# A change to a kernel

A Trainium2 kernel in Tile for eight cores. Each change is traced through the code before it is run; then its result is given, and at the end why.

## The inputs

From the reference program:

~~~python
D_MODEL = 1024
BATCH = 1
SEQ = 1024
DEPTH = 1
CHUNK = 64
Q_BLOCK = 128
PLE_DIM = 256
DEEPNORM_ALPHA = (2 * DEPTH) ** 0.25
DEEPNORM_BETA = (8 * DEPTH) ** -0.25
LN_EPS = 1e-5
RMS_EPS = 1e-6
MIX_WIDTH = D_MODEL
HEAD_DIM = 64
POOL_WIDTH = MIX_WIDTH // 4
POOL_GROUPS = 4
POOL_GROUP_DIM = POOL_WIDTH // POOL_GROUPS
POOL_WINDOWS = (2, 4, 8, 16)
SSD_WIDTH = 3 * MIX_WIDTH // 8
SSD_HEADS = SSD_WIDTH // HEAD_DIM
SSD_GROUPS = 2
SSD_STATE = 128
SSD_CONV = 4
SSD_XBC_WIDTH = SSD_WIDTH + 2 * SSD_GROUPS * SSD_STATE
SB_WIDTH = MIX_WIDTH - POOL_WIDTH - SSD_WIDTH
SB_HEADS = SB_WIDTH // HEAD_DIM
COL_POOL = 0
COL_Z = COL_POOL + POOL_WIDTH
COL_XBC = COL_Z + SSD_WIDTH
COL_DT = COL_XBC + SSD_XBC_WIDTH
COL_Q = COL_DT + SSD_HEADS
COL_K = COL_Q + SB_WIDTH
COL_V = COL_K + SB_WIDTH
IN_COLS = COL_V + SB_WIDTH
D_FF = ((8 * D_MODEL // 3 + 255) // 256) * 256
FFN_CONV = 3
kernel_name = 'hybrid_pool_ssd_stickbreak_deepnorm_trunk'
~~~

The reference program's inputs, by name, type and shape, before any split over the cores:

~~~text
x: bfloat16 [1, 1024, 1024]
p: bfloat16 [1, 1, 1024, 256]
w_in: bfloat16 [1, 1024, 2694]
pool_w: bfloat16 [1, 4, 64, 64]
pool_scale: bfloat16 [1, 256]
ssd_conv_w: bfloat16 [1, 4, 896]
ssd_conv_b: bfloat16 [1, 896]
ssd_dt_bias: bfloat16 [1, 6]
ssd_a_log: bfloat16 [1, 6]
ssd_d: bfloat16 [1, 6]
ssd_norm_w: bfloat16 [1, 384]
w_out: bfloat16 [1, 1024, 1024]
ln1_g: bfloat16 [1, 1024]
ln1_b: bfloat16 [1, 1024]
ffn_w_up: bfloat16 [1, 1024, 5632]
ffn_conv_w: bfloat16 [1, 3, 5632]
ffn_conv_b: bfloat16 [1, 5632]
ffn_w_down: bfloat16 [1, 2816, 1024]
ln2_g: bfloat16 [1, 1024]
ln2_b: bfloat16 [1, 1024]
ple_w_gate: bfloat16 [1, 1024, 1024]
ple_w_proj: bfloat16 [1, 256, 1024]
~~~

## The kernel

This version passes the check below. Parts that the changes do not touch are left out, as marked.

~~~python
from contextlib import ExitStack
import concourse.bass as bass
import concourse.tile as tile
from concourse import mybir
from concourse.libnrt import CoreAddress, get_dma_mask_from_physical, logical_to_physical_core_id
BF = mybir.dt.bfloat16
F32 = mybir.dt.float32
ACT = mybir.ActivationFunctionType
OP = mybir.AluOpType
GROUPS = [list(range(8))]
ALPHA = 2.0 ** 0.25
NEG = -1.0e30
DEP = mybir.DependencyInfo(mybir.DependencyClass.Sync, mybir.DependencyReason.DATA)
def input_shard_spec():
    return {}
def kernel(tc, ins, outs):
    nc = tc.nc
    es = ExitStack()
    ds = bass.ds
    pid_s = nc.sync.partition_id()
    pid_v = nc.vector.partition_id()
    pid_a = nc.scalar.partition_id()
    cst = es.enter_context(tc.sbuf_pool(name="cst", bufs=1))
    wts = es.enter_context(tc.sbuf_pool(name="wts", bufs=1))
    def exchange(out_ap, in_ap, repeat=None, rearrange=None, stream=None):
        with tc.collective(replica_groups=GROUPS, shared_outs=[out_ap], sems=1, stream=stream) as cc:
            inc = cc.remote_dma_broadcast_einops(
                out_ap, in_ap, remote_sem=cc.sems[0], repeat=repeat, rearrange=rearrange)
            cc.wait_inc(cc.sems[0], inc, acquire=[out_ap])
    def after(inst, *earlier):
        for e in earlier:
            tc.add_manual_dep(inst.ins, e.ins.name, DEP, reason="load order")
    pre = []
    def load(out, in_, *gates, depth=4, small=False):
        d = nc.sync.dma_start(out=out, in_=in_)
        after(d, *gates)
        if len(pre) >= depth:
            after(d, pre[-depth])
        if not small:
            pre.append(d)
        return d
    x = ins["x"][0]
    win = ins["w_in"][0].rearrange("(k p) c -> p k c", p=128)
    xkv = cst.tile([128, 1024], BF, name="xkv")
    xtok = cst.tile([128, 1024], BF, name="xtok")
    xhal = cst.tile([32, 1024], BF, name="xhal")
    ms = ExitStack()
    ET = mybir.EngineType
# ... lines 49 to 53 left out
    wxa = wip.tile([128, 8, 512], BF, name="wxa")
    wxb = wip.tile([128, 8, 384], BF, name="wxb")
    wdt = wip.tile([128, 8, 6], BF, name="wdt")
    wk = wip.tile([128, 8, 384], BF, name="wk")
    wv = wip.tile([128, 8, 384], BF, name="wv")
    wq = wip.tile([128, 8, 384], BF, name="wq")
    wp = wip.tile([128, 8, 256], BF, name="wp")
    prmc = cst.tile([28, 128], BF, name="prmc")
    prm = cst.tile([21, 128], BF, name="prm")
    cbr = mxp.tile([128, 896], BF, name="cbr")
    nc.vector.memset(cbr[:], 0.0)
    hp = cst.tile([128, 3, 6], BF, name="hp")
    pwb = cst.tile([128, 2, 128], BF, name="pwb")
    rows = lambda h: h[:].flatten().rearrange("(t p) -> t p", p=128)
    mhalf = cst.tile([128, 2], F32, name="mhalf")
    nc.vector.memset(mhalf[:], -0.5)
    warm = cst.tile([128, 2], F32, name="warm")
    nc.scalar.activation(warm[:], mhalf[:], ACT.Softplus)
    nc.scalar.dma_start(out=xhal[0:16, :], in_=x[ds((pid_a * 64 + 1008) % 1024, 16), :])
    nc.scalar.dma_start(out=xhal[16:32, :], in_=x[ds(pid_a * 64 + 496, 16), :])
    nc.scalar.dma_start(out=prmc[:], in_=rows(ins["ssd_conv_w"]))
    nc.scalar.dma_start(out=cbr[0:1, :], in_=ins["ssd_conv_b"][0:1, :])
# ... lines 76 to 78 left out
    nc.sync.dma_start(out=wxa[:, 0:4, :], in_=win[:, 0:4, 640:1152])
    nc.sync.dma_start(out=xtok[0:64, :], in_=x[ds(pid_s * 64, 64), :])
    nc.sync.dma_start(out=xtok[64:128, :], in_=x[ds(pid_s * 64 + 512, 64), :])
    nc.sync.dma_start(out=wxa[:, 4:8, :], in_=win[:, 4:8, 640:1152])
    nc.sync.dma_start(out=xkv[:], in_=x[ds(pid_s * 128, 128), :])
    for h in range(0, 8, 4):
        nc.sync.dma_start(out=wk[:, h:h + 4, :], in_=win[:, h:h + 4, 1926:2310])
# ... lines 86 to 93 left out
    wrm = cst.tile([128, 512], BF, name="wrm")
    nc.vector.memset(wrm[:], 0.0)
    ident = cst.tile([128, 128], BF, name="ident")
    nc.gpsimd.memset(ident[:], 1.0)
    nc.gpsimd.affine_select(out=ident[:], in_=ident[:], compare_op=OP.is_equal, fill=0.0,
                            base=0, pattern=[[-1, 128]], channel_multiplier=1)
    nones = cst.tile([128, 128], BF, name="nones")
    nc.vector.memset(nones[:], -1.0)
    onesb = cst.tile([128, 128], BF, name="onesb")
    nc.vector.memset(onesb[:], 1.0)
    ones = cst.tile([128, 128], F32, name="ones")
    nc.vector.memset(ones[:], 1.0)
    fsc = cst.tile([128, 24], F32, name="fsc")
# ... lines 107 to 111 left out
    zr = cst.tile([128, 2], BF, name="zr")
    nc.vector.memset(zr[:], 0.0)
    hrow = cst.tile([128, 128], BF, name="hrow")
    nc.vector.memset(hrow[:], 0.5)
    blk = cst.tile([128, 2], F32, name="blk")
# ... lines 117 to 119 left out
    nzt = cst.tile([128, 8], F32, name="nzt")
    nc.vector.memset(nzt[:], 1.0)
    nc.vector.memset(nzt[:, 0:1], 0.0)
    nz = cst.tile([128, 1], F32, name="nz")
    nc.vector.tensor_copy(nz[:], nzt[:, ds(pid_v, 1)])
    iz = cst.tile([128, 1], F32, name="iz")
    nc.vector.tensor_scalar(iz[:], nz[:], -1.0, 1.0, OP.mult, OP.add)
    qs = mxp.tile([128, 3, 128], BF, name="qs")
    hsend = mxp.tile([128, 8, 2, 48], BF, name="hsend")
    nc.vector.memset(hsend[:, 0, 0, :], 0.0)
    acc3 = mxp.tile([128, 768], BF, name="acc3")
    accv = acc3[:].rearrange("p (h c) -> p h c", c=128)
    nc.vector.memset(accv[:, :, 0:64], 0.0)
    m1 = cst.tile([128, 128], F32, name="m1")
    nc.gpsimd.affine_select(out=m1[:], in_=ones[:], compare_op=OP.is_gt, fill=0.0,
                            base=0, pattern=[[-1, 128]], channel_multiplier=1)
    nc.gpsimd.memset(m1[64:128, 0:64], 0.0)
    m2 = cst.tile([128, 128], F32, name="m2")
    nc.gpsimd.affine_select(out=m2[:], in_=ones[:], compare_op=OP.is_ge, fill=0.0,
                            base=0, pattern=[[1, 128]], channel_multiplier=-1)
    nc.gpsimd.memset(m2[0:64, 64:128], 0.0)
    m1b = cst.tile([128, 128], BF, name="m1b")
    nc.gpsimd.tensor_copy(m1b[:], m1[:])
    m2b = cst.tile([128, 128], BF, name="m2b")
    nc.gpsimd.tensor_copy(m2b[:], m2[:])
    wtab = cst.tile([128, 896], BF, name="wtab")
    nc.gpsimd.memset(wtab[:], 0.0)
    nc.gpsimd.affine_select(out=wtab[:], in_=wtab[:], compare_op=OP.is_gt, fill=NEG,
                            base=-384, pattern=[[1, 896]], channel_multiplier=-1)
    ntri = cst.tile([128, 128], BF, name="ntri")
    nc.gpsimd.memset(ntri[:], -1.0)
    nc.gpsimd.affine_select(out=ntri[:], in_=ntri[:], compare_op=OP.is_ge, fill=0.0,
                            base=0, pattern=[[-1, 128]], channel_multiplier=1)
    cnt = cst.tile([128, 2, 64], F32, name="cnt")
    nc.gpsimd.iota(cnt[:], pattern=[[0, 2], [1, 64]], base=1, channel_multiplier=0,
                   allow_small_or_imprecise_dtypes=True)
    nc.gpsimd.memset(pwb[:], 0.0)
    for g in range(4):
        o = 64 * (g % 2)
        nc.sync.dma_start(out=pwb[o:o + 64, g // 2, o:o + 64], in_=ins["pool_w"][0, g])
    kE = mxp.tile([128, 8, 384], BF, name="kE")
    vE = mxp.tile([128, 8, 384], BF, name="vE")
    srecv = mxp.tile([128, 8, 108], F32, name="srecv")
    hprev = mxp.tile([128, 8, 2, 48], BF, name="hprev")
    ce = ExitStack()
    cc = ce.enter_context(tc.collective(replica_groups=GROUPS, shared_outs=[kE[:], vE[:], srecv[:], hprev[:]], sems=4))
    psu = es.enter_context(tc.psum_pool(name="psu", bufs=2))
    psm = es.enter_context(tc.psum_pool(name="psm", bufs=3))
    pso = es.enter_context(tc.psum_pool(name="pso", bufs=1))
    def pt(shape, dt=F32, name="m"):
        return psm.tile(shape, dt, name=name, tag="m")
    def spin(n):
        w = psu.tile([128, 512], F32, name="spin", tag="u")
        for i in range(n):
            nc.tensor.matmul(w[:], lhsT=wrm[:, 0:128], rhs=wrm[:], start=True, stop=True)
    spin(8)
    xT = mxp.tile([128, 8, 2, 80], BF, name="xT")
    pab = [pt([128, 4, 2, 64], BF) for i in range(2)]
    for k in range(8):
        nc.tensor.transpose(pab[k // 4][:, k % 4, :, :].rearrange("p b t -> p (b t)"), xtok[:, k * 128:(k + 1) * 128], ident[:])
    p1 = pt([128, 8, 32], BF)
    for k in range(8):
        nc.tensor.transpose(p1[:, k, :], xhal[:, k * 128:(k + 1) * 128], ident[0:32, 0:32])
    xTm = mxp.tile([128, 8, 128], BF, name="xTm")
    for b in range(2):
# ... lines 185 to 189 left out
    u = mxp.tile([128, 7, 2, 67], BF, name="u")
    def project(t0, t1, eng, halves=((0, 8),), mid=None):
        pxb = pt([128, 3, 2, 67])
        for k0, k1 in halves:
            for t in range(t0, t1):
                wx = wxa[:, :, t * 128:(t + 1) * 128] if t < 4 else wxb[:, :, t * 128 - 512:t * 128 - 384]
                for k in range(k0, k1):
                    nc.tensor.matmul(pxb[:, t - t0, :, :], lhsT=wx[:, k, :], rhs=xT[:, k, :, 13:80],
                                     start=t == t0 and k == 0, stop=k == 7, skip_group_check=True)
            if mid is not None and k1 < 8:
                mid()
        eng(u[:, t0:t1, :, :], pxb[:, 0:t1 - t0, :, :])
    pcv = pt([128, 28], BF)
    project(0, 3, nc.scalar.copy, ((0, 4), (4, 8)), lambda: nc.tensor.transpose(pcv[:], prmc[:], ident[0:28, 0:28]))
    pcc = cst.tile([128, 28], F32, name="pcc")
    nc.vector.tensor_copy(pcc[:], pcv[:])
    dg = wip.tile([128, 28, 128], BF, name="dg", tag="dgz")
    diag = lambda e, j, t: e.tensor_scalar(dg[:, j * 7 + t, :], ident[:], pcc[:, j * 7 + t:j * 7 + t + 1], 0.5, OP.mult, OP.mult)
    for t in (3, 5, 6):
        for j in range(4):
# ... lines 210 to 212 left out
    xkT = mxp.tile([128, 8, 128], BF, name="xkT")
    pxk = [psu.tile([128, 4, 128], BF, name="pxk", tag="u") for i in range(2)]
    for k in range(8):
        nc.tensor.transpose(pxk[k // 4][:, k % 4, :], xkv[:, k * 128:(k + 1) * 128], ident[:])
    nc.vector.tensor_copy(xkT[:, 0:4, :], pxk[0][:])
    nc.scalar.copy(xkT[:, 4:8, :], pxk[1][:])
# ... lines 219 to 222 left out
    for j in range(4):
        diag(nc.vector, j, 4)
    pdt = pt([128, 6])
    for k in range(8):
        nc.tensor.matmul(pdt[:], lhsT=xTm[:, k, :], rhs=wdt[:, k, :], start=k == 0, stop=k == 7)
    dtr = mxp.tile([128, 6], F32, name="dtr")
    nc.vector.tensor_add(dtr[:], pdt[:], hp[:, 0, :])
    dt = mxp.tile([128, 6], F32, name="dt")
    nc.scalar.activation(dt[:], dtr[:], ACT.Softplus)
    ea_log = mxp.tile([128, 6], F32, name="ea_log")
    nc.scalar.activation(ea_log[:], hp[:, 1, :], ACT.Exp)
    def send(i, out_ap, in_ap, **kw):
        inc = cc.remote_dma_broadcast_einops(out_ap, in_ap, remote_sem=cc.sems[i], **kw)
        cc.wait_inc(cc.sems[i], inc, acquire=[out_ap])
    ks = mxp.tile([128, 384], BF, name="ks")
    vs = mxp.tile([128, 384], BF, name="vs")
    pk = pt([128, 3, 128])
    for k0 in range(0, 8, 4):
        for m in range(3):
            for k in range(k0, k0 + 4):
                nc.tensor.matmul(pk[:, m, :], lhsT=wk[:, k, m * 128:(m + 1) * 128], rhs=xkT[:, k, :],
                                 start=m == 0 and k == 0, stop=k == 7, skip_group_check=True)
    nc.vector.tensor_copy(ks[:].rearrange("p (m q) -> p m q", m=3), pk[:])
    send(0, kE[:], ks[:], repeat="R p f -> S p R f")
    adt = mxp.tile([128, 6], F32, name="adt")
    nc.vector.scalar_tensor_tensor(adt[:], dt[:], -1.0, ea_log[:], OP.mult, OP.mult)
    ahl = mxp.tile([128, 2, 6], BF, name="ahl")
    nc.vector.tensor_copy(ahl[:, 0, :], adt[:])
    nc.vector.tensor_sub(ahl[:, 1, :], adt[:], ahl[:, 0, :])
    a2hl = mxp.tile([128, 2, 2, 6], BF, name="a2hl")
    for b in range(2):
        nc.vector.tensor_scalar(a2hl[:, :, b, :], ahl[:], blk[:, b:b + 1], None, OP.mult)
    adtM = mxp.tile([128, 2, 6, 128], BF, name="adtM", tag="adtM")
    for g in range(2):
        for i in range(2):
            nc.gpsimd.tensor_tensor(adtM[:, i, 3 * g:3 * g + 3, :], m2b[:].unsqueeze(1).to_broadcast([128, 3, 128]),
                                    ahl[:, i, 3 * g:3 * g + 3].unsqueeze(2).to_broadcast([128, 3, 128]), OP.mult)
    th = mxp.tile([128, 7, 128], F32, name="th", tag="th")
    xa = mxp.tile([128, 7, 128], BF, name="xa")
    fl = lambda a: a.rearrange("p t c -> p (t c)")
    def conv(t0, t1):
        pc_ = psu.tile([128, 4, 128], F32, name="pconv", tag="u")
        for t in range(t0, t1):
            for j in range(4):
                nc.tensor.matmul(pc_[:, t - t0, :], lhsT=dg[:, j * 7 + t, :], rhs=u[:, t, :, j:j + 64],
                                 start=j == 0, stop=False)
            nc.tensor.matmul(pc_[:, t - t0, :], lhsT=cbr[:, t * 128:(t + 1) * 128], rhs=hrow[:], start=False, stop=True)
        nc.scalar.activation(th[:, t0:t1, :], pc_[:, 0:t1 - t0, :], ACT.Tanh)
        nc.vector.scalar_tensor_tensor(fl(xa[:, t0:t1, :]), fl(th[:, t0:t1, :]), 1.0, fl(pc_[:, 0:t1 - t0, :]),
                                       OP.add, OP.mult)
    conv(0, 4)
    project(4, 7, nc.scalar.copy)
    cmask = cst.tile([128, 4, 64], BF, name="cmask")
    for j in range(4):
        nc.vector.tensor_copy(cmask[:, j, :], wtab[:, ds(pid_v * 64 + (384 - 128 * j), 64)])
    inv = cst.tile([128, 2, 2, 64], F32, name="inv")
    for t in range(2):
        for hf in range(2):
            w = float((2, 4, 8, 16)[2 * t + hf])
            s = slice(64 * hf, 64 * hf + 64)
            nc.vector.tensor_scalar_min(cnt[s, t, :], cnt[s, t, :], w)
            nc.vector.memset(inv[s, t, :, :], 1.0 / w)
    icnt = cst.tile([128, 2, 64], F32, name="icnt")
    nc.vector.reciprocal(icnt[:], cnt[:])
    nc.vector.tensor_sub(icnt[:], icnt[:], inv[:, :, 0, :])
    nc.vector.scalar_tensor_tensor(inv[:, :, 0, :], icnt[:], iz[:], inv[:, :, 0, :], OP.mult, OP.add)
    pdd = pt([128, 4, 6])
    for i in range(2):
        nc.tensor.matmul(pdd[:, 0, :], lhsT=m1b[:], rhs=ahl[:, i, :], start=i == 0, stop=i == 1)
    for i in range(2):
        nc.tensor.matmul(pdd[:, 1, :], lhsT=m2b[:], rhs=ahl[:, i, :], start=i == 0, stop=i == 1)
    for i in range(2):
        nc.tensor.matmul(pdd[:, 2:4, :], lhsT=onesb[:], rhs=a2hl[:, i], start=i == 0, stop=i == 1)
    dec = mxp.tile([128, 4, 6], F32, name="dec")
# ... lines 297 to 299 left out
    dtd = mxp.tile([128, 6], F32, name="dtd")
    nc.vector.tensor_tensor(dtd[:], dt[:], dec[:, 0, :], OP.mult)
    E6 = mxp.tile([128, 6, 128], BF, name="E6")
    G6 = mxp.tile([128, 6, 128], BF, name="G6")
    def block_decays(g):
        pde = psu.tile([128, 3, 128], F32, name="pde", tag="u")
        for i in range(2):
            nc.tensor.matmul(pde[:], lhsT=m1b[:], rhs=adtM[:, i, 3 * g:3 * g + 3, :], start=i == 0, stop=i == 1)
        nc.scalar.activation(E6[:, 3 * g:3 * g + 3, :], pde[:], ACT.Exp)
    block_decays(0)
    conv(4, 7)
    for m in range(3):
        pq = pt([128, 128])
        for k in range(8):
            nc.tensor.matmul(pq[:], lhsT=wq[:, k, m * 128:(m + 1) * 128], rhs=xTm[:, k, :], start=k == 0, stop=k == 7)
        nc.vector.tensor_scalar(qs[:, m, :], pq[:], 0.125, None, OP.mult)
        if m == 1:
            block_decays(1)
            nc.scalar.activation(warm[:], mhalf[:], ACT.Softplus)
    ptr = pt([128, 5, 128], BF)
    for t in (0, 1, 2, 3, 4):
        nc.tensor.transpose(ptr[:, t, :], xa[:, t, :], ident[:])
    pcb = pso.tile([128, 2, 128], F32, name="pcb", tag="po")
    for g in range(2):
        nc.tensor.matmul(pcb[:, g, :], lhsT=xa[:, 3 + g, :], rhs=xa[:, 5 + g, :], start=True, stop=True)
    cb = mxp.tile([128, 2, 128], F32, name="cb")
    nc.scalar.copy(cb[:], pcb[:])
    pv = pt([128, 384])
    for k in range(8):
        nc.tensor.matmul(pv[:], lhsT=xkT[:, k, :], rhs=wv[:, k, :], start=k == 0, stop=k == 7)
    vst = nc.scalar.copy(vs[:], pv[:])
    send(3, vE[:], vs[:], repeat="R p f -> S p R f")
    nc.gpsimd.tensor_tensor(cb[:], cb[:], m2[:].unsqueeze(1).to_broadcast([128, 2, 128]), OP.mult)
    for g in range(2):
        nc.gpsimd.tensor_tensor(G6[:, 3 * g:3 * g + 3, :], cb[:, g, :].unsqueeze(1).to_broadcast([128, 3, 128]),
                                E6[:, 3 * g:3 * g + 3, :], OP.mult)
    bch = lambda a: a.unsqueeze(2).to_broadcast([128, 6, 64])
    xst = mxp.tile([128, 6, 64], BF, name="xst")
    nc.vector.tensor_copy(xst[:].rearrange("p h c -> p (h c)"), ptr[:, 0:3, :].rearrange("p t c -> p (t c)"))
    btok = mxp.tile([128, 2, 128], BF, name="btok")
    nc.vector.tensor_copy(btok[:], ptr[:, 3:5, :])
    gp = nc.gpsimd
    xdt = mxp.tile([128, 6, 64], BF, name="xdt")
    xdd = mxp.tile([128, 6, 64], BF, name="xdd")
    nc.vector.tensor_tensor(xdd[:], xst[:], bch(dtd[:]), OP.mult)
    nc.vector.tensor_tensor(xdt[:], xst[:], bch(dt[:]), OP.mult)
    ssend = mxp.tile([128, 8, 108], F32, name="ssend")
    nc.gpsimd.tensor_copy(ssend[:, :, 96:108],
                          tot.rearrange("p b h -> p (b h)").unsqueeze(1).to_broadcast([128, 8, 12]))
    xsD = mxp.tile([128, 6, 64], BF, name="xsD")
    wz = wip.tile([128, 8, 384], BF, name="wz", tag="dgz")
    for h in range(2):
        load(wz[:, 4 * h:4 * h + 4, :], win[:, 4 * h:4 * h + 4, 256:640], vst)
    def block_states():
        for b in range(2):
            pst = pt([128, 384])
            for g in range(2):
                nc.tensor.matmul(pst[:, g * 192:(g + 1) * 192], lhsT=btok[b * 64:b * 64 + 64, g, :],
# ... lines 358 to 364 left out
        wo = wts.tile([128, 8, 1024], BF, name="wo")
        wosrc = ins["w_out"][0].rearrange("(k p) c -> p k c", p=128)
        for i in range(8):
            load(wo[:, i, :], wosrc[:, i, :], *((sst,) if i < 3 else ()))
        wpj = wts.tile([128, 2, 1024], BF, name="wpj")
        for k in range(2):
            load(wpj[:, k, :], ins["ple_w_proj"][0, k * 128:k * 128 + 128, :])
        ptok = cst.tile([128, 256], BF, name="ptok")
        load(ptok[0:64, :], ins["p"][0, 0][ds(pid_s * 64, 64), :], small=True)
        load(ptok[64:128, :], ins["p"][0, 0][ds(pid_s * 64 + 512, 64), :], small=True)
        wg = wts.tile([128, 8, 1024], BF, name="wg")
        gsrc = ins["ple_w_gate"][0].rearrange("(k p) c -> p k c", p=128)
        for i in range(8):
            load(wg[:, i, :], gsrc[:, i, :])
        fprm = cst.tile([8, 352], BF, name="fprm")
        load(
            fprm[0:6, :],
            ins["ffn_conv_w"][0].rearrange("j (g c) -> (j g) c", g=2)[:, ds(pid_s * 352, 352)], small=True)
        load(
            fprm[6:8, :],
            ins["ffn_conv_b"][:].rearrange("a (g c) -> (a g) c", g=2)[:, ds(pid_s * 352, 352)], small=True)
        wup = wts.tile([128, 8, 2, 352], BF, name="wup")
        upsrc = ins["ffn_w_up"][0].rearrange("(k p) (g c) -> p k g c", p=128, g=2)
        for k in range(0, 8, 2):
            for g in range(2):
                load(wup[:, k:k + 2, g, :], upsrc[:, k:k + 2, g, ds(pid_s * 352, 352)])
        return wo, wpj, ptok, wg, fprm, wup
    units = [(7, 6), (5, 4), (3,), (2,), (1,), (0,)]
    def key(kb, t, par):
        return kE[par * 64:par * 64 + 64, kb, t * 128:(t + 1) * 128]
    def qry(t, par, c0):
        return qs[par * 64:par * 64 + 64, t, c0:128]
    def masked(ap, kb):
        nc.tensor.matmul(ap, lhsT=ident[:], rhs=cmask[:, kb % 4, :].unsqueeze(1).to_broadcast([128, 3, 64]),
                         start=False, stop=True, skip_group_check=True)
    def scores(ps, u):
        for s, kb in enumerate(u):
            for t in range(3):
                for par in range(2):
                    c = s * 192 + t * 64 if len(u) == 2 else t * 128
                    nc.tensor.matmul(ps[par][:, c:c + 128 // len(u)], lhsT=key(kb, t, par),
                                     rhs=qry(t, par, 64 if len(u) == 2 else 0), start=c == 0, stop=False,
                                     skip_group_check=True)
        for s, kb in enumerate(u):
            for par in range(2):
                if len(u) == 2:
                    masked(ps[par][:, s * 192:s * 192 + 192], kb)
                else:
                    masked(ps[par][:, 0:384].rearrange("p (t c) -> p t c", c=128)[:, :, 0:64], kb)
    s2 = mxp.tile([128, 2, 2, 80], F32, name="s2")
    s4 = mxp.tile([128, 2, 2, 80], F32, name="s4")
    s8 = mxp.tile([128, 2, 80], F32, name="s8")
    s16 = mxp.tile([128, 2, 80], F32, name="s16")
    pw = mxp.tile([128, 2, 2, 64], F32, name="pw")
    pd = mxp.tile([128, 2, 2, 64], BF, name="pd")
    u0 = mxp.tile([128, 2, 2, 80], F32, name="u0")
    H = lambda L, s: L[:].rearrange("p (e c) -> p e c", e=2)[:, :, s * 192:(s + 1) * 192]
    E2 = lambda a: a[:].rearrange("p (e c) -> p e c", e=2)
    Ls = []
    kept = {}
    accs = [acc3]
    zt = mxp.tile([128, 384], F32, name="zt")
    zg = mxp.tile([128, 384], F32, name="zg")
    pz = pu = None
    for i, un in enumerate(units):
        L = mxp.tile([128, 768], BF, name="L%d" % i)
        if i == 3:
            ph = (pt([128, 384]), pso.tile([128, 384], F32, name="ph", tag="po"))
# ... lines 433 to 435 left out
        else:
            ps = psu.tile([128, 2, 512], F32, name="ps", tag="u")
            scores((ps[:, 0], ps[:, 1]), un)
            kept[i] = ps
            if i == 5:
                pu = pt([128, 2, 160])
                for t in range(2):
                    for k in range(8):
                        nc.tensor.matmul(pu[:, t, :], lhsT=wp[:, k, t * 128:(t + 1) * 128],
                                         rhs=xT[:, k, :, :].rearrange("p b t -> p (b t)"), start=k == 0, stop=k == 7)
            if i == 1:
                wo, wpj, ptok, wg, fprm, wup = block_states()
            nc.scalar.activation(E2(L), ps[:, :, 0:384], ACT.Softplus)
        Ls.append(L)
        if i == 1:
            a5 = mxp.tile([128, 384], BF, name="a5")
            nc.vector.tensor_add(E2(a5), H(Ls[0], 0), H(Ls[0], 1))
            a4 = mxp.tile([128, 384], BF, name="a4")
            nc.vector.tensor_add(E2(a4), E2(a5), H(Ls[1], 0))
            q4 = lambda a: a.rearrange("p e (t c) -> p e t c", c=64)
            nc.vector.tensor_tensor(acc3[:].rearrange("p (e t c) -> p e t c", e=2, t=3)[:, :, :, 64:128], q4(E2(a4)),
                                    q4(H(Ls[1], 1)), OP.add)
        if 2 <= i < 5:
            nacc = mxp.tile([128, 768], BF, name="acc%d" % (4 - i))
            nc.vector.tensor_add(nacc[:], accs[-1][:], L[:])
            accs.append(nacc)
    wpool = mx.enter_context(tc.sbuf_pool(name="wpool", bufs=2))
    po = pso.tile([128, 3, 128], F32, name="po", tag="po")
    def seg(ps, a, b, lhsT, rhs):
        for par in range(2):
            nc.tensor.matmul(ps[:, par, a:b], lhsT=lhsT, rhs=rhs[:, par, :], start=False, stop=True, skip_group_check=True)
    def weights(i):
        un, L = units[i], Ls[i]
        if i >= 4:
            ps = kept[i]
        else:
            ps = psu.tile([128, 2, 512], F32, name="ps", tag="u")
            scores((ps[:, 0], ps[:, 1]), un)
        seg(ps, 0, 384, ntri[:], E2(L))
        if i == 0:
            seg(ps, 192, 384, nones[:], H(L, 0))
        elif i == 1:
            seg(ps, 0, 192, nones[:], E2(a5))
            seg(ps, 192, 384, nones[:], E2(a4))
        else:
            seg(ps, 0, 384, nones[:], E2(accs[i - 2]))
        W = wpool.tile([128, 768], BF, name="W")
        nc.scalar.activation(E2(W), ps[:, :, 0:384], ACT.Exp)
        return W
    def values(i, W, first, last):
        un = units[i]
        for h in range(6):
            o = 64 * (h % 2)
            vl = lambda kb: vE[:, kb, h * 64:h * 64 + 64]
            def mm(c0, c1, kb, rhs):
                nc.tensor.matmul(po[o:o + 64, h // 2, c0:c1], lhsT=vl(kb), rhs=rhs,
                                 start=first and h < 2, stop=last, skip_group_check=True)
            if len(un) == 2:
                for s, kb in enumerate(un):
                    c = h % 2 * 384 + s * 192 + h // 2 * 64
                    mm(64, 128, kb, W[:, c:c + 64])
            else:
                c = h % 2 * 384 + h // 2 * 128
                mm(0, 128, un[0], W[:, c:c + 128])
    cuts = ((0, 512), (512, 896), (896, 1024))
    mixT = cst.tile([128, 8, 128], BF, name="mixT")
    y1 = mxp.tile([128, 6, 64], F32, name="y1")
    hg = mxp.tile([128, 384], F32, name="hg")
    sq = mxp.tile([128, 384], F32, name="sq")
    ss = mxp.tile([128, 2], F32, name="ss")
    hgn = mxp.tile([128, 384], BF, name="hgn")
    Wt = {}
    order = [4, 5, 0, 1, 2, 3]
    for n, i in enumerate(order):
        Wt[i] = weights(i)
        if n == 0:
                pprm = pt([128, 21], BF)
                nc.tensor.transpose(pprm[:], prm[:], ident[0:21, 0:21])
                pc = cst.tile([128, 21], F32, name="pc")
                nc.vector.tensor_copy(pc[:], pprm[:])
                nc.vector.tensor_scalar(pc[:, 0:5], pc[:, 0:5], 1.0 / ALPHA, None, OP.mult)
        if n == 1:
            sdec = mxp.tile([128, 6, 8, 16], F32, name="sdec", tag="th")
            ssta = mxp.tile([128, 6, 8, 16], F32, name="ssta", tag="adtM")
            sout = mxp.tile([128, 6, 8, 16], F32, name="sout")
            for b, e in ((1, gp), (0, nc.vector)):
                e.tensor_copy(
                    sdec[:, :, :, b * 8:b * 8 + 8],
                    srecv[:, :, 96 + b * 6:102 + b * 6].rearrange("p r h -> p h r").unsqueeze(2).to_broadcast([128, 6, 8, 8]))
            nc.vector.memset(sdec[:, :, :, 0:1], 0.0)
            for b in range(2):
# ... lines 527 to 572 left out
        if n == 4:
            pmx = pt([128, 2, 128])
            for t in range(2):
                nc.tensor.matmul(pmx[:, t, :], lhsT=pwb[:, t, :], rhs=pd[:, t, :, :].rearrange("p b c -> p (b c)"),
# ... lines 577 to 584 left out
        if n == 5:
            pwo = [pt([128, b - a]) for a, b in cuts]
            for c, (c0, c1) in enumerate(cuts):
                nc.tensor.matmul(pwo[c][:], lhsT=ident[:], rhs=xtok[:, c0:c1], start=True, stop=False)
        if n >= 1 and n != 3:
            values(order[n - 1], Wt[order[n - 1]], n == 1, False)
    pth = psu.tile([128, 3, 128], BF, name="pth", tag="u")
    for t in range(3):
        nc.tensor.transpose(pth[:, t, :], hgn[:, t * 128:(t + 1) * 128], ident[:])
    for t in range(3):
        nc.vector.tensor_scalar(mixT[:, 2 + t, :], pth[:, t, :], pc[:, 2 + t:3 + t], None, OP.mult)
    wi.close()
    ltp = es.enter_context(tc.sbuf_pool(name="ltp", bufs=1, side="right", reuse_waits="tile"))
    bc = ltp.tile([128, 2, 1024], BF, name="bc")
    st = cst.tile([128, 3, 6], F32, name="st")
    def project_out(n, ks, last=False):
        a, b = cuts[n]
        for k in ks:
            nc.tensor.matmul(pwo[n][:], lhsT=mixT[:, k, :], rhs=wo[:, k, a:b], start=False, stop=last and k == 7)
        if last:
            nc.vector.bn_stats(st[:, n, :], pwo[n][:])
    project_out(0, range(2))
    values(3, Wt[3], False, True)
    for t in range(3):
        nc.vector.tensor_scalar(mixT[:, 5 + t, :], po[:, t, :], 1.0 / ALPHA, None, OP.mult)
# ... lines 610 to 613 left out
    wdn = [ltp.tile([128, 8, 1024], BF, name="wdn%d" % t) for t in range(2)]
    dsrc = ins["ffn_w_down"][0].rearrange("(r q) c -> r q c", r=8)
    def load_dn(tl, t, *gate):
        if t < 2:
            for r in range(0, 8, 2):
                load(tl[:, r:r + 2, :], dsrc[r:r + 2, t * 128:t * 128 + 128, :].rearrange("r q c -> q r c"), *gate)
        else:
            for h in range(2):
                load(tl[h * 64:h * 64 + 64, 0:4, :], dsrc[h::2, 256:320, :].rearrange("r q c -> q r c"), *gate)
            for h in range(4):
                load(tl[h * 32:h * 32 + 32, 4:6, :], dsrc[h::4, 320:352, :].rearrange("r q c -> q r c"), *gate)
    wdn.append(fx.tile([128, 6, 1024], BF, name="wdn2"))
    x1E = fx.tile([128, 4, 8, 2, 128], BF, name="x1E", tag="big")
    cx = ExitStack()
    cc = cx.enter_context(tc.collective(replica_groups=GROUPS, shared_outs=[x1E[:]], sems=4, stream="x1"))
    def send_x1(b):
        dst = x1E[:, b].rearrange("p r k c -> p r (k c)")
        inc = cc.remote_dma_broadcast_einops(
            dst, x1s[:, 2 * b:2 * b + 2, :].rearrange("p k c -> p (k c)"), remote_sem=cc.sems[b],
            repeat="R p f -> S p R f")
        cc.wait_inc(cc.sems[b], inc, acquire=[dst])
    pT = cst.tile([128, 2, 128], BF, name="pT")
    pp = psu.tile([128, 2, 128], BF, name="pp", tag="u")
    for k in range(2):
        nc.tensor.transpose(pp[:, k, :], ptok[:, k * 128:(k + 1) * 128], ident[:])
    nc.scalar.copy(pT[:], pp[:])
    project_out(0, range(5, 8), True)
    project_out(1, range(5, 8), True)
    project_out(2, range(8), True)
    eps = cst.tile([128, 1], F32, name="eps")
    nc.gpsimd.memset(eps[:], 1e-5 / ALPHA ** 2)
    nc.scalar.activation(warm[:], ones[:, 0:2], ACT.Sqrt)
    def ln_scale(st):
        mv = cst.tile([128, 2], F32, name="mv")
        nc.vector.bn_aggr(mv[:], st[:].rearrange("p a b -> p (a b)"))
        sd = cst.tile([128, 1], F32, name="sd")
        nc.scalar.activation(sd[:], mv[:, 1:2], ACT.Sqrt, bias=eps[:])
        rs = cst.tile([128, 1], F32, name="rs")
        return mv, sd, rs
    def ln_shift(mv, rs):
        nmr = cst.tile([128, 1], F32, name="nmr")
        nc.vector.scalar_tensor_tensor(nmr[:], mv[:, 0:1], -1.0, rs[:], OP.mult, OP.mult)
        return nmr
    ppj = psu.tile([128, 1024], F32, name="pf", tag="u")
# ... lines 658 to 661 left out
    pfx = pso.tile([128, 24], F32, name="pfx", tag="po")
    for t in range(2):
        nc.tensor.matmul(pfx[:, t * 8:t * 8 + 8], lhsT=fprm[:, t * 128:t * 128 + 128], rhs=ident[0:8, 0:8],
                         start=True, stop=True)
    for q in range(2):
        nc.tensor.matmul(pfx[q * 64:q * 64 + 64, 16:20], lhsT=fprm[:, 256:320], rhs=ident[0:8, q:8:2],
                         start=True, stop=True)
    for q in range(4):
        nc.tensor.matmul(pfx[q * 32:q * 32 + 32, 20:24], lhsT=fprm[:, 320:352], rhs=ident[0:8, q % 2:8:2],
                         start=True, stop=True)
    spin(1)
    mv, sd, rs = ln_scale(st)
    nc.vector.reciprocal(rs[:], sd[:])
    nmr = ln_shift(mv, rs)
    xh = ltp.tile([128, 1024], BF, name="xh")
    x1s = cst.tile([128, 8, 128], BF, name="x1s")
    for a, b in ((0, 256), (256, 512)):
        nc.vector.tensor_scalar(xh[:, a:b], pwo[0][:, a:b], mv[:, 0:1], rs[:], OP.subtract, OP.mult)
    fcs = cst.tile([128, 24], F32, name="fcs")
    nc.scalar.copy(fcs[:], pfx[:])
    for n, a, b in ((1, 512, 768), (1, 768, 896), (2, 896, 1024)):
        nc.scalar.activation(xh[:, a:b], pwo[n][:, a - cuts[n][0]:b - cuts[n][0]], ACT.Identity, bias=nmr[:], scale=rs[:])
    nc.gpsimd.tensor_tensor(fcs[:], fcs[:], fsc[:], OP.mult)
    fc = fcs[:, 0:16].rearrange("p (t c) -> p t c", t=2)
    fcx = fcs[:, 16:24].rearrange("p (t c) -> p t c", t=2)
    for n in range(2):
        for hf in range(2):
            pool, tag = ((psu, "u"), (pso, "po"), (psm, "m"), (psm, "m"))[2 * n + hf]
            pxh = pool.tile([128, 2, 128], BF, name="pxh", tag=tag)
            ks = [4 * n + 2 * hf + i for i in range(2)]
            for i, k in enumerate(ks):
                nc.tensor.transpose(pxh[:, i, :], xh[:, k * 128:(k + 1) * 128], ident[:])
            for i, k in enumerate(ks):
                o, src = x1s[:, k, :], pxh[:, i, :]
                if hf:
                    nc.scalar.activation(o, src, ACT.Identity, bias=pc[:, 13 + k:14 + k], scale=pc[:, 5 + k:6 + k])
                else:
                    nc.vector.tensor_scalar(o, src, pc[:, 5 + k:6 + k], pc[:, 13 + k:14 + k], OP.mult, OP.add)
    for b in range(4):
        send_x1(b)
    pj = cst.tile([128, 1024], BF, name="pj")
    nc.scalar.mul(pj[:], ppj[:], 0.5 / ALPHA)
    cx.close()
    wnx = fx.tile([128, 8, 192], BF, name="wnx")
    for g in range(2):
        nc.gpsimd.tensor_copy(wnx[:, :, g * 64:g * 64 + 64], wup[:, :, g, 256:320])
        nc.gpsimd.tensor_copy(wnx[:, :, 128 + g * 32:160 + g * 32], wup[:, :, g, 320:352])
    ms.close()
    ms = ExitStack()
    ms.enter_context(tc.manual_schedule(engines={ET.PE, ET.Activation, ET.DVE, ET.Pool}))
    x1T = lambda k: x1s[:, k, :]
    sg = fx.tile([128, 1024], F32, name="sg")
    pgt = [pt([128, 512]) for n in range(2)]
    for h in range(2):
        for n in range(2):
            for k in range(4 * h, 4 * h + 4):
                nc.tensor.matmul(pgt[n][:], lhsT=x1T(k), rhs=wg[:, k, n * 512:(n + 1) * 512],
                                 start=k == 0, stop=k == 7)
    for n in range(2):
        nc.scalar.activation(sg[:, n * 512:(n + 1) * 512], pgt[n][:], ACT.Tanh, scale=0.5)
    ple = fx.tile([128, 1024], BF, name="ple")
    nc.vector.scalar_tensor_tensor(ple[:], sg[:], 1.0, pj[:], OP.add, OP.mult)
    pdn = [pt([128, b - a]) for a, b in cuts]
    g1 = fx.tile([128, 2, 1024], BF, name="g1")
    res = fx.tile([128, 1024], F32, name="res")
    resb = fx.tile([128, 1024], BF, name="resb")
    cbuf = es.enter_context(tc.sbuf_pool(name="cbuf", bufs=2))
    ffr = []
    def taps(c, pf, col, w, first):
        for lag in (1, 2):
            o = lag if first else 0
            nc.vector.scalar_tensor_tensor(c[:, o:w], pf[:, col + o - lag:col + w - lag], w1(lag), c[:, o:w], OP.mult, OP.add)
    def act_send(t, fr, asd, n):
        exchange(fr[0:n], asd[0:n].rearrange("p s b c -> p s (b c)"), rearrange="R p S f -> S p R f",
                 stream="a%d" % t)
    for t in range(3):
        asd = fx.tile([128, 8, 2, 64], BF, name="asd%d" % t)
        fr = fx.tile([128, 8, 128], BF, name="ffr%d" % t)
        ffr.append(fr)
        if t < 2:
            cs = []
            for g in range(2):
                pf = psu.tile([128, 1024], F32, name="pf", tag="u")
                for ks in [range(k, k + 2) for k in range(0, 8, 2)] if t == 0 and g == 0 else (range(8),):
                    for b in range(2):
                        for k in ks:
                            mm = nc.tensor.matmul(
                                pf[:, b * 512:(b + 1) * 512], lhsT=wup[:, k, g, t * 128:t * 128 + 128],
                                rhs=x1E[:, k // 2, :, k % 2, b * 64:(b + 1) * 64], start=k == 0, stop=k == 7)
                if t == 0 and g == 0:
                    for i, nm in enumerate(("ln1_g", "ln1_b")):
                        load(g1[:, i, :], ins[nm][0].partition_broadcast(128), mm)
# ... lines 754 to 760 left out
                c = cbuf.tile([128, 1024], F32, name="c%d" % g)
                nc.scalar.activation(c[:], pf[:], ACT.Identity, bias=fc[:, t, 6 + g:7 + g], scale=fc[:, t, 4 + g:5 + g])
                w1 = lambda lag: fc[:, t, 4 - 2 * lag + g:5 - 2 * lag + g]
                taps(c, pf, 0, 1024, True)
                cs.append(c)
            sl = cbuf.tile([128, 1024], F32, name="sl")
            nc.scalar.activation(sl[:], cs[0][:], ACT.Silu)
# ... lines 768 to 772 left out
        px = psu.tile([128, 1024], F32, name="pf", tag="u")
# ... lines 774 to 777 left out
        cx = cbuf.tile([128, 1024], F32, name="c0")
        nc.scalar.activation(cx[:], px[:], ACT.Identity, bias=fcx[:, 0, 3:4], scale=fcx[:, 0, 2:3])
        w1 = lambda lag: fcx[:, 0, 2 - lag:3 - lag]
        taps(cx, px, 0, 1024, True)
        py = psu.tile([128, 1024], F32, name="pf", tag="u")
# ... lines 783 to 786 left out
        for k in range(8):
            for b in range(2):
                nc.tensor.matmul(py[b * 64:b * 64 + 64, 510:512], lhsT=wnx[:, k, 128:192],
                                 rhs=x1E[:, k // 2, 7, k % 2, 62:64] if b else zr[:], start=k == 0, stop=k == 7)
        cy = cbuf.tile([128, 1024], F32, name="c1")
        nc.scalar.activation(cy[:, 0:512], py[:, 512:1024], ACT.Identity, bias=fcx[:, 1, 3:4], scale=fcx[:, 1, 2:3])
        w1 = lambda lag: fcx[:, 1, 2 - lag:3 - lag]
        taps(cy, py, 512, 512, False)
        sl = cbuf.tile([128, 1024], F32, name="sl")
        nc.scalar.activation(sl[64:128, :], cx[0:64, :], ACT.Silu)
        sy = fx.tile([128, 512], F32, name="sy")
# ... lines 798 to 802 left out
        for b in range(2):
            q = slice(b * 64 + 32, b * 64 + 64)
            nc.vector.tensor_tensor(asd[64:96, :, b, :], sy[q, :].rearrange("p (s c) -> p s c", s=8),
                                    cy[q, 0:512].rearrange("p (s c) -> p s c", s=8), OP.mult)
        act_send(t, fr, asd, 96)
        fpk = fx.tile([128, 6, 128], BF, name="fpk")
# ... lines 809 to 813 left out
    for n, (a, b) in enumerate(cuts):
        nc.tensor.matmul(pdn[n][:], lhsT=ident[:], rhs=resb[:, a:b], start=True, stop=False, skip_group_check=True)
    nc.scalar.activation(warm[:], ones[:, 0:2], ACT.Sqrt)
    st2 = cst.tile([128, 3, 6], F32, name="st2")
    for t in range(3):
        n = 8 if t < 2 else 6
        for m, (a, b) in enumerate(cuts):
            for r in range(n):
                nc.tensor.matmul(pdn[m][:], lhsT=ffr[t][:, r, :], rhs=wdn[t][:, r, a:b],
                                 start=False, stop=t == 2 and r == n - 1, skip_group_check=True)
            if t == 2:
                nc.vector.bn_stats(st2[:, m, :], pdn[m][:])
    mv, sd, rs = ln_scale(st2)
    fin = fx.tile([128, 1024], BF, name="fin")
    xo = fx.tile([128, 512], F32, name="xo")
    xp = fx.tile([128, 512], BF, name="xp")
# ... lines 830 to 839 left out
    finE = fx.tile([128, 8, 1024], BF, name="finE", tag="big")
    lots = [(c, c + 256) for c in range(0, 1024, 256)]
    cargo = [(0, slice(0, 64)), (0, slice(64, 128))] + [(n, slice(0, 128)) for n in range(1, 4)]
    def store(cs):
        for b, q in enumerate((nc.sync, nc.scalar)):
            dst = outs[0][0, b * 512:(b + 1) * 512, cs[0]:cs[1]].rearrange("(r i) c -> i r c", r=8)
            q.dma_start(out=dst[:, 1:8, :], in_=finE[b * 64:b * 64 + 64, 1:8, cs[0]:cs[1]])
# ... lines 847 to 872 left out
~~~

## The check

Each version is built for the chip and then run in the instruction-level simulator with its race detector on. The run must end, and the outputs must be finite and agree with the reference within bounds. A version can fail by a data race, a semaphore race, a deadlock, NaN or inf, wrong values, a read of memory that it has not written, or a refusal by the build. The simulator fills memory that was never written with NaN and refuses most reads of bytes that still belong to an earlier tile. Tile gives a tile its slot at its first write; tiles of one tag take their slots in the order in which the code first writes them, while other ready work may be reordered; a deadlock over slots is found when the kernel is built.

## Change 1, to the kernel above

~~~diff
--- before.py
+++ after.py
@@ -394,9 +394,11 @@
         return kE[par * 64:par * 64 + 64, kb, t * 128:(t + 1) * 128]
     def qry(t, par, c0):
         return qs[par * 64:par * 64 + 64, t, c0:128]
-    def masked(ap, kb):
-        nc.tensor.matmul(ap, lhsT=ident[:], rhs=cmask[:, kb % 4, :].unsqueeze(1).to_broadcast([128, 3, 64]),
-                         start=False, stop=True, skip_group_check=True)
+    def masked(view, kb):
+        for par, half in ((0, 0), (1, 1), (1, 0), (0, 1)):
+            q = slice(half * 64, half * 64 + 64)
+            nc.tensor.matmul(view(par), lhsT=ident[q, :], rhs=cmask[q, kb % 4, :].unsqueeze(1).to_broadcast([64, 3, 64]),
+                             start=False, stop=par != half, skip_group_check=True)
     def scores(ps, u):
         for s, kb in enumerate(u):
             for t in range(3):
@@ -406,11 +408,10 @@
                                      rhs=qry(t, par, 64 if len(u) == 2 else 0), start=c == 0, stop=False,
                                      skip_group_check=True)
         for s, kb in enumerate(u):
-            for par in range(2):
-                if len(u) == 2:
-                    masked(ps[par][:, s * 192:s * 192 + 192], kb)
-                else:
-                    masked(ps[par][:, 0:384].rearrange("p (t c) -> p t c", c=128)[:, :, 0:64], kb)
+            if len(u) == 2:
+                masked(lambda par: ps[par][:, s * 192:s * 192 + 192], kb)
+            else:
+                masked(lambda par: ps[par][:, 0:384].rearrange("p (t c) -> p t c", c=128)[:, :, 0:64], kb)
     s2 = mxp.tile([128, 2, 2, 80], F32, name="s2")
     s4 = mxp.tile([128, 2, 2, 80], F32, name="s4")
     s8 = mxp.tile([128, 2, 80], F32, name="s8")
@@ -684,16 +685,23 @@
     nc.gpsimd.tensor_tensor(fcs[:], fcs[:], fsc[:], OP.mult)
     fc = fcs[:, 0:16].rearrange("p (t c) -> p t c", t=2)
     fcx = fcs[:, 16:24].rearrange("p (t c) -> p t c", t=2)
+    x1T = lambda k: x1s[:, k, :]
+    def gate(n, ks):
+        for k in ks:
+            nc.tensor.matmul(pgt[n][:], lhsT=x1T(k), rhs=wg[:, k, n * 512:(n + 1) * 512], start=k == 0, stop=k == 7)
     for n in range(2):
         for hf in range(2):
             pool, tag = ((psu, "u"), (pso, "po"), (psm, "m"), (psm, "m"))[2 * n + hf]
             pxh = pool.tile([128, 2, 128], BF, name="pxh", tag=tag)
+            if n == 1 and hf == 1:
+                pgt = [pt([128, 512])]
+                gate(0, range(2))
             ks = [4 * n + 2 * hf + i for i in range(2)]
             for i, k in enumerate(ks):
                 nc.tensor.transpose(pxh[:, i, :], xh[:, k * 128:(k + 1) * 128], ident[:])
             for i, k in enumerate(ks):
                 o, src = x1s[:, k, :], pxh[:, i, :]
-                if hf:
+                if hf and k != 6:
                     nc.scalar.activation(o, src, ACT.Identity, bias=pc[:, 13 + k:14 + k], scale=pc[:, 5 + k:6 + k])
                 else:
                     nc.vector.tensor_scalar(o, src, pc[:, 5 + k:6 + k], pc[:, 13 + k:14 + k], OP.mult, OP.add)
@@ -709,14 +717,12 @@
     ms.close()
     ms = ExitStack()
     ms.enter_context(tc.manual_schedule(engines={ET.PE, ET.Activation, ET.DVE, ET.Pool}))
-    x1T = lambda k: x1s[:, k, :]
     sg = fx.tile([128, 1024], F32, name="sg")
-    pgt = [pt([128, 512]) for n in range(2)]
-    for h in range(2):
-        for n in range(2):
-            for k in range(4 * h, 4 * h + 4):
-                nc.tensor.matmul(pgt[n][:], lhsT=x1T(k), rhs=wg[:, k, n * 512:(n + 1) * 512],
-                                 start=k == 0, stop=k == 7)
+    pgt.append(pt([128, 512]))
+    gate(0, range(2, 4))
+    gate(1, range(4))
+    gate(0, range(4, 8))
+    gate(1, range(4, 8))
     for n in range(2):
         nc.scalar.activation(sg[:, n * 512:(n + 1) * 512], pgt[n][:], ACT.Tanh, scale=0.5)
     ple = fx.tile([128, 1024], BF, name="ple")
~~~

### Trace

1. The diff, in order.
   - `masked` takes a `view` function and issues four K=64 matmuls, in the order (par,half) = (0,0), (1,1), (1,0), (0,1). It touches `ident`, `cmask` and the two score banks.
   - `scores` calls `masked` once per `kb` instead of once per `par`.
   - `x1T` and a new `gate(n, ks)` move above the `pxh` loop.
   - `pgt[0]` (tag "m") is allocated, and `gate(0, range(2))` is issued, before the fourth `pxh`.
   - Column block k=6 of `x1s` moves from ScalarE to VectorE.
   - After `ms.close()`, `pgt[1]` is appended and the remaining gate products are issued in four calls.

2. Operands of `masked`. For half=0, `ident[0:64, :]` is [64,128] and the broadcast `cmask[0:64, kb % 4, :]` is [64,3,64]: K=64, M=128, N=192. Both operands start at partition 0. For half=1 both start at 64. The output starts at partition 0 and covers 128 partitions. Shapes and start partitions are legal. `ident` and `cmask` are written whole before the scores.

3. Is the arithmetic the same? Half 0 adds the mask to output rows 0-63 and zero to rows 64-127; half 1 does the opposite. Each par receives both halves: par 0 from (0,0) and (0,1), par 1 from (1,1) and (1,0). `stop=par != half` gives False, False, True, True, so each par's second half carries stop. No `start` is set, so no bits are cleared, and the earlier score matmuls wrote every column. If the additions land one after another, the sums equal the old ones. The closures read `s` and `ps` immediately, inside the same trip.

4. Which banks and row groups do the scores use? `ps = psu.tile([128, 2, 512], F32, ...)` is 4096 bytes per partition: bank A for `ps[:, 0]`, bank B for `ps[:, 1]`. `key(kb, t, par)` starts at partition 64*par, so par 0 (rows 0-63) writes only bank A and par 1 (rows 64-127) only bank B. Adjacent score matmuls of different row tiles therefore never share a bank. The old `masked` used all 128 rows, so neither of its two matmuls was a row tile beside another row tile.

5. The new sequence at i=0, units (7,6), kb=7, s=0, columns 0:192:
   - (0,0): rows 0-63, bank A.
   - (1,1): rows 64-127, bank B.
   - (1,0): rows 0-63, bank B.
   - (0,1): rows 64-127, bank A.

   The question is what separates the second and third. They write the same bank B, the same 128 partitions and the same 192 columns from different row tiles. (1,0) shares its row tile with (0,0), not with (1,1). The Trainium skill's TensorE page says matmuls on distinct row groups run concurrently, starting about 4 ns apart, in program order. That order is no completion wait. (1,1) can start close behind (0,0), and once rows 0-63 are free (1,0) can run while (1,1) is still streaming or draining.

6. Does Tile put a wait there? Both are TensorE instructions on one tile, so they receive queue order only; that is enough except across row tiles. The printed code adds no manual dependency. The Trainium skill's PSUM page says two TensorE writes from different row tiles of one tiling mode into one bank × quadrant raise a collision at four or more fp32 columns per matmul. Here there are 192 columns and all four quadrants. The suspicion is not closed; it leads to a bank conflict.

7. Other trips. At s=1 (kb=6), the first matmul (0,0) writes bank A with rows 0-63, directly after s=0's (0,1) wrote bank A with rows 64-127: a second such pair. At i=2 (kb=3) only one `masked` call runs, with view [128,3,64]; the pair (1,1),(1,0) remains. At i=3, `ph` has one tile per par; separate tiles do not help, because both halves write `ph[1]`. The last trip, i=5 (kb=0), repeats the pair. `weights(i)` for i<4 calls `scores` again, with the same pairs.

8. After a `masked` call, `seg` uses `ntri[:]` with K=128. It occupies both row groups, so it is not one small row tile beside another. The exposed pairs are those inside and between the `masked` calls.

9. Slots of tag "m", three of them. `pwo[0..2]` hold them all. First writes then run: `pxh` (1,0), `pgt[0]`, `pxh` (1,1), `pgt[1]`, then `pdn` three times. The two `pxh` and `pgt[0]` need the three `pwo` released; the last readers of those are the `xh` normalisations on VectorE and ScalarE, written earlier and waiting on none of the new tiles. `pgt[1]` needs a released slot; `pxh` (1,0) is freed by the affines for k=4,5. `pdn` follows the Tanh reads and the last `pxh` affines. No slot cycle appears.

10. Can `gate(0, range(2))` stall for ever? It reads `x1s` k=0,1, written by VectorE from the n=0, hf=0 transposes issued earlier, and `wg` k=0,1, loaded from `block_states`. Lines of that function are left out, but the printed `wg` loads are tied to earlier loads, not to these transposes. The `gate` waits end.

11. Gate accumulation. Group 0 runs k=0,1, then 2,3, then 4..7; start only at k=0, stop at k=7. Group 1 runs 0..3, then 4..7. Each [128,512] F32 tile fills its own bank, so transposes in between clear no bits of `pgt[0]`. Every k is added once. `pgt` is bound before the first `gate` call.

12. k=6. VectorE writes `x1s[:, 6, :]` and ScalarE `x1s[:, 7, :]`, both reading one `pxh` bank. These are two different engines on one tensor's bank, which Tile serialises. `tensor_scalar` takes bf16 PSUM input and [128,1] F32 scalars with MULT then ADD, the same affine. `send_x1(3)` reads both blocks, and the dependency covers both writers.

13. Weighing. The gate reordering and the k=6 move close. The first fault met is in the first `scores` call: (1,1) and (1,0), 192 columns into bank B from different row tiles, with queue order only. It recurs in every unit. Sums would be right if the accesses happened to be serial, so a race or bank-conflict report is likelier than wrong values. The remaining doubt is whether the detector models row-tile overlap on one engine. The forecast is a PSUM bank conflict.

Verdict before the run: it fails with a data race (chance of passing: 25 in 100).

### Result

The version failed with a data race.

~~~text
concourse.bass_interp.WorkerRaceCondition: Worker process crashed during simulation: 1 (exit code 1), 3 (exit code 1), 4 (exit code 1), 5 (exit code 1)
Worker 1 raised bass_rust.PsumBankConflict: PSUM bank conflict (core 0): PE WRITE(ps_602) and the earlier PE WRITE(ps_602) both use PSUM bank 3, partitions 0-31, and nothing orders them: the earlier instruction is PE instruction #438 and engine PE is only synchronized with PE instructions through #380. PSUM collision: two Tensor Engine matmuls from different row tiles (stationary operands at SBUF partitions 64 and 0, tiling mode 64x128) write the same PSUM bank quadrant (partitions 0-127 and 0-127) without ordering. The PE array runs different row tiles of one tiling mode concurrently; on trn2 [cut]
Prior Instruction I-616 :  PE Matmult out=[dt.float32@ps_602_set+512:[[1024, 128], [1, 192]]] in=[dt.bfloat16@cmask_463_set+16576:[[256, 64], [0, 3], [1, 64]], dt.bfloat16@ident_158_set+8192:[[128, 64], [1, 128]]] start_tensor_calc=False stop_tensor_calc=False tile_size=(64, 128) tile_position=(64, 0) ldweights=False  layer=timed_kernel
Current Instruction I-617 :  PE Matmult out=[dt.float32@ps_602_set+512:[[1024, 128], [1, 192]]] in=[dt.bfloat16@cmask_463_set+192:[[256, 64], [0, 3], [1, 64]], dt.bfloat16@ident_158_set:[[128, 64], [1, 128]]] start_tensor_calc=False stop_tensor_calc=True tile_size=(64, 128) tile_position=(0, 0) ldweights=False  layer=timed_kernel
Prior Instruction Traceback:
File "kernel.py", line 439, in kernel
scores((ps[:, 0], ps[:, 1]), un)
File "kernel.py", line 412, in scores
masked(lambda par: ps[par][:, s * 192:s * 192 + 192], kb)
File "kernel.py", line 400, in masked
nc.tensor.matmul(view(par), lhsT=ident[q, :], rhs=cmask[q, kb % 4, :].unsqueeze(1).to_broadcast([64, 3, 64]),
~~~

## Trying a fix

Steps 5 and 6 found it: I-616 is (1,1) at SBUF partition 64, I-617 is (1,0) at 0, both writing bank 3 over partitions 0-127. The repair must give each mask half only its own 64 output partitions; the other 64 receive only zeros.

~~~diff
--- before.py
+++ after.py
@@ -398,6 +398,6 @@
         for par, half in ((0, 0), (1, 1), (1, 0), (0, 1)):
             q = slice(half * 64, half * 64 + 64)
-            nc.tensor.matmul(view(par), lhsT=ident[q, :], rhs=cmask[q, kb % 4, :].unsqueeze(1).to_broadcast([64, 3, 64]),
-                             start=False, stop=par != half, skip_group_check=True)
+            nc.tensor.matmul(view(par, q), lhsT=ident[q, q], rhs=cmask[q, kb % 4, :].unsqueeze(1).to_broadcast([64, 3, 64]),
+                             start=False, stop=True, skip_group_check=True)
     def scores(ps, u):
         for s, kb in enumerate(u):
@@ -410,7 +410,7 @@
         for s, kb in enumerate(u):
             if len(u) == 2:
-                masked(lambda par: ps[par][:, s * 192:s * 192 + 192], kb)
+                masked(lambda par, q: ps[par][q, s * 192:s * 192 + 192], kb)
             else:
-                masked(lambda par: ps[par][:, 0:384].rearrange("p (t c) -> p t c", c=128)[:, :, 0:64], kb)
+                masked(lambda par, q: ps[par][q, 0:384].rearrange("p (t c) -> p t c", c=128)[:, :, 0:64], kb)
     s2 = mxp.tile([128, 2, 2, 80], F32, name="s2")
     s4 = mxp.tile([128, 2, 2, 80], F32, name="s4")
~~~

Each mask product becomes 64x64, and rows 0-63 write only partitions 0-63, rows 64-127 only 64-127, so no quadrant meets both row tiles among the masks. The mask sums stay equal. The risk is the preceding scores: par 1 writes all of its bank from rows 64-127 before (1,0). That pair changes tiling mode, from 64x128 to 64x64, and the message names concurrency only within one mode, though its text is cut. Chance of passing: 77 in 100.

The patched version passed the check.

The run confirms that the simulator finds no conflict in the patched version; it was not run on a chip. The patch cures the fault with no added wait and keeps the K=64 halves. "par 1 writes all of its bank" is false: the scores fill columns 0:384 of 512. The scores of par 0 also precede (0,1) across row tiles. That the mode change orders both pairs rests on the pass. The measurement on the Trainium skill's PSUM page is for row tiles of one tiling mode, so for a chip that ordering is not shown here. "The repair must" is too strong: real waits between the conflicting writes would also have been a repair.

## Why change 1 failed

The deciding rule stands in the Trainium skill's PSUM page: matmuls from different row tiles of one tiling mode may not write one bank × quadrant unsynchronised. Before the change each mask product had K=128 and used the whole array, so it was no row tile beside another of its mode. A chip would be harmed: the page measured error 1004 from four fp32 columns upward (this kernel not run there).

The trace in hindsight. The forecast was right, and steps 5 and 6 decided it. Step 7's second pair, (0,1) then the next call's (0,0) in bank A, was not reached by the failing run. In the patched version those two write different partitions. Step 8 is incomplete. In the failing version the last par 1 scores, from rows 64-127 into bank B, and (1,0), from rows 0-63, were also of one tiling mode with queue order only; so were the par 0 scores and (0,1) in bank A. A wait for the end of (1,1) before (1,0) would have covered these, since matmuls complete in program order, but not step 7's pair between two calls. Step 10 rests partly on left-out lines of `block_states`, and step 7's i=3 trip on a left-out `scores` call. Step 13's doubt is settled: the detector does model row-tile overlap. The gate reordering and the k=6 move remain in the patched version and passed the simulator with it.

To carry over. When a full-height accumulating matmul is split into K=64 halves, list row tile, PSUM bank and output partitions for each in issue order, the matmuls before the split ones included. Two different row tiles of one tiling mode writing one bank × quadrant need a wait or an explicit drain between them, since TensorE queue order does not separate them; or each row tile can keep to banks or quadrants of its own.
